# A change to a kernel

A Trainium2 kernel in raw Bass. Each change is traced through the code before it is run; then its result is given, and at the end why.

## The inputs

From the reference program:

~~~python
D_MODEL = 1024
BATCH = 1
SEQ = 256
DEPTH = 2
N_A_LAYERS = DEPTH // 2
N_B_LAYERS = DEPTH - N_A_LAYERS
N_DENSE = (DEPTH + 1) // 2
N_MOE = DEPTH // 2
RMS_EPS = 1e-6
A_HEADS = 4
A_INNER = D_MODEL
A_HEAD_DIM = A_INNER // A_HEADS
A_CONV = 4
A_CHUNK = 64
B_HEADS = 16
B_HEAD_DIM = D_MODEL // B_HEADS
B_KV_GROUPS = 4
B_REP = B_HEADS // B_KV_GROUPS
CMP_LEN = 32
CMP_STRIDE = 16
CMP_HIDDEN = 256
SEL_BLOCK = 64
SEL_TOPN = 16
WINDOW = 512
NSA_Q_BLOCK = 32
FORCED_SCORE = 1e4
FFN_DENSE = 2816
N_EXPERTS = 8
TOP_K = 2
FFN_EXPERT = 3584
FFN_TOKEN_BLOCK = 128
kernel_name = "yoco_mlstm_nsa_moe_block"
_drawn_inputs = setup_inputs
def setup_inputs(seed: int = 0) -> dict:
    key = jax.random.key(seed)
    ks = jax.random.split(key, 24)
    f32 = jnp.float32
    def nrm(k, shape, s):
        return jax.random.normal(k, shape, f32) * s
    D = D_MODEL
    HD = B_HEADS * B_HEAD_DIM
    GD = B_KV_GROUPS * B_HEAD_DIM
    i_bias = nrm(ks[4], (N_A_LAYERS, A_HEADS), 0.1)
    f_bias = jnp.linspace(3.0, 6.0, A_HEADS, dtype=f32)[None, :] + nrm(ks[5], (N_A_LAYERS, A_HEADS), 0.1)
    return {
        "x": nrm(ks[0], (BATCH, SEQ, D), 1.0),
        "norm_mix": 1.0 + nrm(ks[1], (DEPTH, D), 0.02),
        "norm_ffn": 1.0 + nrm(ks[2], (DEPTH, D), 0.02),
        "a_w_in": nrm(ks[3], (N_A_LAYERS, D, 4 * A_INNER + 2 * A_HEADS), D ** -0.5),
        "a_b_gate": jnp.concatenate([i_bias, f_bias], axis=-1),
        "a_conv": nrm(ks[6], (N_A_LAYERS, A_CONV, 2 * A_INNER), A_CONV ** -0.5),
        "a_norm_h": 1.0 + nrm(ks[7], (N_A_LAYERS, A_INNER), 0.02),
        "a_w_out": nrm(ks[8], (N_A_LAYERS, A_INNER, D), A_INNER ** -0.5),
        "norm_kv": 1.0 + nrm(ks[9], (D,), 0.02),
        "b_w_kv": nrm(ks[10], (D, 6 * GD), D ** -0.5),
        "b_cmp_pos": nrm(ks[11], (CMP_LEN, 2, B_HEAD_DIM), 0.02),
        "b_cmp_w1": nrm(ks[12], (2, CMP_LEN * B_HEAD_DIM, CMP_HIDDEN), (CMP_LEN * B_HEAD_DIM) ** -0.5),
        "b_cmp_w2": nrm(ks[13], (2, CMP_HIDDEN, B_HEAD_DIM), CMP_HIDDEN ** -0.5),
        "b_w_q": nrm(ks[14], (N_B_LAYERS, D, HD + 3 * B_HEADS), D ** -0.5),
        "b_b_gate": nrm(ks[15], (N_B_LAYERS, 3 * B_HEADS), 0.02),
        "b_w_out": nrm(ks[16], (N_B_LAYERS, HD, D), HD ** -0.5),
        "f_w_gu": nrm(ks[17], (N_DENSE, D, 2 * FFN_DENSE), D ** -0.5),
        "f_w_down": nrm(ks[18], (N_DENSE, FFN_DENSE, D), FFN_DENSE ** -0.5),
        "m_router": nrm(ks[19], (N_MOE, D, N_EXPERTS), D ** -0.5),
        "m_w_gu": nrm(ks[20], (N_MOE, N_EXPERTS, D, 2 * FFN_EXPERT), D ** -0.5),
        "m_w_down": nrm(ks[21], (N_MOE, N_EXPERTS, FFN_EXPERT, D), FFN_EXPERT ** -0.5),
        "norm_final": 1.0 + nrm(ks[22], (D,), 0.02),
    }
def setup_inputs(seed=0):
    import zlib
    import numpy as np
    out = dict(_drawn_inputs(seed))
    spreads = {}
    factors = {'norm_kv': 2.724, 'b_cmp_pos': 3.321, 'b_b_gate': 5.025, 'norm_final': 2.824}
    for name, (base, spread) in spreads.items():
        noise = np.random.default_rng([zlib.crc32(name.encode()), seed]).standard_normal(out[name].shape)
        drawn = base * np.exp(spread * noise) if base else spread * noise
        out[name] = __import__('jax').numpy.asarray(drawn.astype(out[name].dtype))
    for name, factor in factors.items():
        out[name] = (out[name] * factor).astype(out[name].dtype)
    return out
~~~

## The kernel

This version passes the check below. Parts that the changes do not touch are left out, as marked.

~~~python
import concourse.bass as bass
from concourse import mybir
from contextlib import ExitStack
P = 128
D, T = 1024, 256
NT, KD = T // P, D // P
HA, DA = 4, 256
HB, DB, G, R = 16, 64, 4, 4
NC_, CL, CS = 15, 32, 16
CH = 256
FD, NE, FE = 2816, 8, 3584
EPS = 1e-6
# ... lines 13 to 15 left out
SLOT = 2048
RAW, SPLIT = 7, 4
# ... lines 18 to 21 left out
XW = 2 * 16 * G * NC_ + 12
XM = G * NC_ + 12
AHEAD = 3
SC = 4
TURN = 4
C_GAIN = 0
C_CONV = C_GAIN + 56
# ... lines 29 to 33 left out
WS = 72
C_END = C_WS + KD * WS
def trunk(nc, x, packed, wts, moe, norm_ffn1, norm_final, out):
    F32, FR, I32 = mybir.dt.float32, mybir.dt.float32r, mybir.dt.int32
# ... lines 38 to 41 left out
    def sb(name, shape, dt=F32, at=None):
        size = 4
        for n in shape[1:]:
            size *= n
        if at is None:
            at = edge[0]
            edge[0] = (at + size + 31) // 32 * 32
        return nc.alloc_sbuf_tensor_at(name, list(shape), dt, offset=at), at
    raw, raw_at = sb("raw", [P, RAW, SLOT])
    w_hi, _ = sb("w_hi", [P, SPLIT, SLOT], FR)
    w_lo, _ = sb("w_lo", [P, RAW, SLOT], FR, raw_at)
    xs, _ = sb("xs", [P, NT, D])
    xn, xn_at = sb("xn", [P, NT, D])
    ht_hi, ht_at = sb("ht_hi", [P, KD, T], FR)
    ht_lo, _ = sb("ht_lo", [P, KD, T], FR)
    at_hi, a0 = sb("at_hi", [P, 22 * T], FR)
    at_lo, _ = sb("at_lo", [P, 22 * T], FR)
    arena_end = edge[0]
    sg, sg_at = sb("sg", [P, NT, 512])
    av, _ = sb("av", [P, NT, 512])
    pk, pk_at = sb("pk", [P, C_END])
    ws_hi, _ = sb("ws_hi", [P, KD, WS], FR)
    ws_lo, _ = sb("ws_lo", [P, KD, WS], FR)
    ident, _ = sb("ident", [P, P])
    tri_mask, tri_at = sb("tri_mask", [P, T])
    small, small_at = sb("small", [P, 512])
    sel_oh, _ = sb("sel_oh", [P, NT, P], FR)
    slot_iota, _ = sb("slot_iota", [P, P])
    rows, _ = sb("rows", [4, 8, T], F32, sg_at)
    o = a0
    qk, _ = sb("qk", [P, 16, T], F32, o); o += 16 * T * 4
    va, _ = sb("va", [P, NT, HA, DA + 1], F32, o); o += NT * HA * (DA + 1) * 4
    og, _ = sb("og", [P, NT, D], F32, o); o += NT * D * 4
    wd, _ = sb("wd", [P, HA, 384], F32, o); o += HA * 384 * 4
    pd, _ = sb("pd", [P, 2, 384], F32, o); o += 2 * 384 * 4
    nsel, _ = sb("nsel", [4, HA, P], F32, o); o += HA * P * 4
    assert o <= arena_end
    o = a0
    kt, _ = sb("kt", [P, 2, G, T], F32, o); o += 2 * G * T * 4
    vv, _ = sb("vv", [P, NT, 2, G * DB], F32, o); o += NT * 2 * G * DB * 4
    qt, _ = sb("qt", [P, 8, T], F32, o); o += 8 * T * 4
    ct_at = o
    ct, _ = sb("ct", [P, 2, G, T], F32, o); o += 2 * G * T * 4
    xf_at = o
    xf, _ = sb("xf", [P, XW], F32, o); o += (XW * 4 + 31) // 32 * 32
    hidt, _ = sb("hidt", [P, 2, 2, G * NC_], F32, o); o += 4 * G * NC_ * 4
    vbd, _ = sb("vbd", [P, G, R * DB], F32, o); o += G * R * DB * 4
    kc, _ = sb("kc", [P, G * NC_], F32, o); o += 64 * 4
    dat, _ = sb("dat", [P, NT, T], F32, o); o += NT * T * 4
    att, _ = sb("att", [P, 2, 2, 32], F32, o); o += 128 * 4
    gat, _ = sb("gat", [P, NT, 48], F32, o); o += 96 * 4
    coef, _ = sb("coef", [P, 2, 32], F32, o); o += 64 * 4
    assert o <= arena_end, (o, arena_end)
    xc_hi, _ = sb("xc_hi", [P, XW], FR, ct_at)
    xc_lo, _ = sb("xc_lo", [P, XW], FR, sg_at)
    hid, _ = sb("hid", [G * NC_, 2, CH], F32, small_at)
    sc, _ = sb("sc", [P, SC, 512], F32, xf_at)
    ptg = [sb("pt_even", [P, 4, R, P], F32, sg_at)[0], sb("pt_odd", [P, 4, R, P], F32, ct_at)[0]]
    pc, _ = sb("pc", [P, HB, 32], F32, small_at)
    hg_hi, _ = sb("hg_hi", [P, NT, D], FR, a0 + 28 * P * 4)
    hg_lo, _ = sb("hg_lo", [P, NT, D], FR, a0 + 22 * T * 4 + 28 * P * 4)
    pct, _ = sb("pct", [P, NT, 512], F32, xn_at)
    rows_g, _ = sb("rows_g", [P, D], F32, xn_at)
    y_hi, _ = sb("y_hi", [P, D], FR, xn_at)
    y_lo, _ = sb("y_lo", [P, D], FR, xn_at + D * 4)
    g1b, _ = sb("g1b", [P, D], F32, sg_at)
    gfb, _ = sb("gfb", [P, D], F32, ht_at)
    dcb, dcb_at = sb("dcb", [P, NT, HB, NC_])
    cval, _ = sb("cval", [P, NT, NC_])
    ones, _ = sb("ones", [P, P])
    tri1, _ = sb("tri1", [P, P])
    tri8, _ = sb("tri8", [P, NE, NE])
    selt, _ = sb("selt", [P, 2 * P], FR)
    gcol, _ = sb("gcol", [P, 1])
    iot, _ = sb("iot", [P, NE])
    tab, _ = sb("tab", [1, 32], I32)
    posj, _ = sb("posj", [P, NT, COLS])
    gatej, _ = sb("gatej", [P, NT, COLS])
    consts, _ = sb("consts", [P, 4])
    stats, _ = sb("stats", [P, 64])
    cmx, _ = sb("cmx", [P, 2, HB])
    big8, _ = sb("big8", [P, 2, NT * NE * NE], F32, dcb_at)
    rt, _ = sb("rt", [P, 16, NT * NE])
    picks, _ = sb("picks", [P, 12, NE], F32, dcb_at)
    pwork, _ = sb("pwork", [P, NT, 8, NE], F32, dcb_at + 12 * NE * 4)
# ... lines 127 to 132 stand in the diff
        return ctx.enter_context(nc.semaphore(name))
    landed = [sem(f"landed{i}") for i in range(RAW)]
    s_hi, s_lo, s_used, s_hh = sem("hi_ready"), sem("lo_ready"), sem("slot_used"), sem("half_hi_ready")
# ... lines 136 to 142 left out
    s_xt, s_hth, s_htl = sem("transposed"), sem("ht_hi_ready"), sem("ht_lo_ready")
    s_y, s_xu = sem("y_ready"), sem("x_updated")
    s_gp, s_rows = sem("gate_product"), sem("rows_ready")
    s_sf, s_sfc = sem("small_features"), sem("small_features_copied")
# ... lines 147 to 150 left out
    s_v, s_vc, s_o, s_oc = sem("v_product"), sem("v_copied"), sem("o_product"), sem("o_gated")
# ... lines 152 to 155 left out
    s_kva, s_kvd = sem("kv_copied_act"), sem("kv_copied_dve")
    s_xf, s_xch = sem("blocks_ready"), sem("blocks_hi")
    s_hid, s_hidt, s_hidc = sem("hidden_ready"), sem("hidden_transposed"), sem("hidden_t_copied")
    s_w2, s_kc = sem("compressed"), sem("compressed_copied")
    s_qc = sem("q_copied")
    s_ng, s_ngb, s_nge = sem("nsa_gates"), sem("nsa_gates_biased"), sem("nsa_gates_exp")
# ... lines 162 to 172 left out
    s_gah, s_gal = sem("gathered_hi"), sem("gathered_lo")
    s_gc, s_gates = sem("place_gates_copied"), sem("token_gates_ready")
# ... lines 175 to 181 stand in the diff
        ring = {id(raw): RAW, id(w_lo): RAW}.get(id(buf), SPLIT)
        return buf[:, n % ring, :].rearrange("p (a b) -> p a b", b=b)
# ... lines 184 to 190 left out
    def tile_ready(engine, sem_, c, t, n):
        if t == 0:
            engine.wait_ge(sem_, c + 1)
        else:
            engine.wait_ge(s_used, n + 1)
# ... lines 196 to 199 left out
    def _(sp):
        def load(n, src, base=0, off=0):
            if base or n >= RAW:
                sp.wait_ge(s_used, off + n - RAW + 1)
# ... lines 204 to 304 left out
    def _(act):
        a = nc.scalar.activation
        done = [0]
        def split_to(m):
            while done[0] <= min(m, N0 - 1 + TURN):
                n = done[0]
                act.wait_ge(landed[n % RAW], 16 * (n // RAW + 1))
                if n >= SPLIT:
                    act.wait_ge(s_used, n - SPLIT + 1)
                a(w_hi[:, n % SPLIT, :], raw[:, n % RAW, :], ACT.Copy).then_inc(s_hi, 1)
                done[0] += 1
        def split_half(n, second):
            if not second:
                act.wait_ge(landed[n % RAW], 16 * (n // RAW + 1))
                act.wait_ge(s_used, n - SPLIT + 1)
            w = slice(1024 * second, 1024 * second + 1024)
            a(w_hi[:, n % SPLIT, w], raw[:, n % RAW, w], ACT.Copy).then_inc(s_hi if second else s_hh, 1)
            if second:
                done[0] += 1
        def squares(i, updates=None):
            for t in range(NT):
                if updates is not None:
                    act.wait_ge(s_xu, updates + 2 * (t + 1))
# ... lines 328 to 343 stand in the diff
            a(rows[:, 2, :], rows[:, 2, :], ACT.Exp, scale=-1.0).then_inc(s_ac, 1)
            act.wait_ge(s_ac, 1)
            a(rows[:, 2, :], rows[:, 2, :], ACT.Ln, bias=consts[0:4, 1:2]).then_inc(s_lnd, 1)
        def em_rows():
            act.wait_ge(s_rows, 1)
            a(rows[:, 7, :], rows[:, 6, :], ACT.Exp, scale=-1.0).then_inc(s_rows, 1)
            act.wait_ge(s_cols, 1)
            a(small[:, 16:32], B[5][:, 0:16], ACT.Copy).then_inc(s_colc, 1)
        for s in range(8):
            split_to(s + AHEAD)
            act.wait_ge(s_used, QK0 + s + 1)
            for b in (0, 1):
                blk = 2 * s + b
                a(qk[:, blk, :], B[s % 3][:, b * 256:b * 256 + 256], ACT.Copy,
                  scale=pk[:, C_CONV + 4 * blk + 3:C_CONV + 4 * blk + 4]).then_inc(s_qka, 1)
# ... lines 359 to 363 left out
        for h in range(HA):
            act.wait_ge(s_arg, 2 * h + 2)
            act.wait_ge(s_colc, 1)
            a(wd[:, h, 0:T], wd[:, h, 0:T], ACT.Exp, bias=small[:, 16 + h:17 + h]).then_inc(s_wd, 1)
            a(wd[:, h, T:384], wd[:, h, T:384], ACT.Exp, bias=small[:, 20 + h:21 + h]).then_inc(s_wd, 1)
        for c in range(2):
            split_to(V0 + 2 * c + 1 + AHEAD)
            for t in range(NT):
                tile_ready(act, s_v, c, t, V0 + 2 * c + 1)
                a(va[:, t, 2 * c:2 * c + 2, 0:DA], B[2 + t - 2 * c][:, :].rearrange("p (h d) -> p h d", h=2),
                  ACT.Copy).then_inc(s_vc, 1)
# ... lines 375 to 378 left out
        def head_out(h):
            act.wait_ge(s_den, h + 1)
            for t in range(NT):
                a(xn[:, t, h * DA:(h + 1) * DA], num_banks(h)[t][:, 0:DA], ACT.Copy,
                  scale=stats[:, 52 + t:53 + t]).then_inc(s_hs, 1)
# ... lines 384 to 389 left out
        for h in range(HA):
            split_to(O0 + h + AHEAD)
# ... lines 392 to 394 left out
                o_gate(0)
            if h < 3:
# ... lines 397 to 406 stand in the diff
        def dense_high(c):
            for b in range(2 if c < 5 else 1):
                act_high(B[4 + b][:, :], at_hi[:, (4 * c + 2 * b) * T:(4 * c + 2 * b + 2) * T], 2 * c + b + 1)
        for c in range(6):
            n = FF0 + 4 * c
            width = 512 if c < 5 else 256
            split_to(n + (1 if c < 5 else 0) + AHEAD)
# ... lines 414 to 419 left out
                dense_high(c - 1)
            split_to(n + (3 if c < 5 else 1) + AHEAD)
# ... lines 422 to 429 stand in the diff
            lower = bank[0:64, :].rearrange("p (b t) -> p b t", b=2)
# ... lines 431 to 470 stand in the diff
        def cmp_t(t):
            act.wait_ge(s_ct, t + 1)
            a(pct[:, cmp_tile(t), :], B[7][:, :], ACT.Copy).then_inc(s_ctc, 1)
        def head_exp(n):
            lk = P * (head(n)[0] + 1)
            act.wait_ge(s_ab, n + 1)
            for b in range(2):
                v = sc[:, n % SC, b * lk:(b + 1) * lk]
                a(v, v, ACT.Exp, bias=att[:, 0, b, n:n + 1], accum_out=att[:, 1, b, n:n + 1]).then_inc(s_ae, 1)
        def head_t(n):
# ... lines 481 to 485 left out
            a(ptg[grp % 2][:, 0:blocks, n % R, :], B[(3, 6)[n % 2]][:, 0:blocks * P].rearrange("p (b q) -> p b q", b=blocks),
              ACT.Copy).then_inc(s_atc, 1)
        def group_high(grp):
            t, g = ORDER[grp]
            act.wait_ge(s_av, grp + 1)
            for odd in range(2):
                a(ht_hi[64 * odd:64 * odd + 64, 2 * g:2 * g + 2, t * P:(t + 1) * P],
                  B[4 + grp % 2][0:64, :].rearrange("p (k o q) -> p o k q", k=2, o=2)[:, odd, :, :],
                  ACT.Copy).then_inc(s_aoh, 1)
        head_exp(0)
        for n in range(2 * HB):
            first = sc[:, n % SC, 0:P * (head(n)[0] + 1)]
            act.wait_ge(s_cf, n + 1)
            a(first, first, ACT.Copy, scale=coef[:, 0, n:n + 1]).then_inc(s_sca, 1)
# ... lines 500 to 505 left out
            if n in (4, 12):
# ... lines 507 to 514 stand in the diff
        group_high(2 * G - 1)
        act.dma_start(g1b[:], norm_ffn1.partition_broadcast(P).rearrange("p a d -> p (a d)")).then_inc(s_g1b, 16)
# ... lines 517 to 523 stand in the diff
            act.wait_ge(s_hgx, t + 1)
            a(hg_hi[:, t, :], xn[:, t, :], ACT.Copy).then_inc(s_hgh, 1)
        act.wait_ge(s_le, 1)
        a(rt[:, 2, :], rt[:, 1, :], ACT.Exp).then_inc(s_lex, 1)
        def gathered_rows(n):
            for h in range(2):
                act.wait_ge(s_ga, n + h + 1)
                a(rows_g[:, h * 512:(h + 1) * 512], B[h][:, :], ACT.Copy).then_inc(s_gr, 1)
        def gathered_high(n, width=P):
            for h in range(2):
                act.wait_ge(s_gt, n + h + 1)
                a(ht_hi[:, 2 * h:2 * h + 2, :].rearrange("p k (o t) -> p (k o) t", o=2)[:, :, 0:width],
                  B[4 + h][:, :].rearrange("p (k t) -> p k t", k=4)[:, :, 0:width], ACT.Copy).then_inc(s_gah, 1)
        gathered_rows(0)
        gathered_high(0)
        def job(i, kind):
            nxt = [TURN]
            def split(m):
                while nxt[0] <= m:
                    n = N0 + nxt[0]
                    act.wait_ge(landed[n % RAW], at_job(i, kind, 16 * JOB_SLOTS // RAW, 16 * (n // RAW + 1)))
                    act.wait_ge(s_used, at_job(i, kind, JOB_SLOTS, n - SPLIT + 1))
                    a(w_hi[:, (n + kind * JOB_SLOTS) % SPLIT, :], raw[:, n % RAW, :], ACT.Copy).then_inc(s_hi, 1)
                    nxt[0] += 1
            def used(s):
                act.wait_ge(s_used, at_job(i, kind, JOB_SLOTS, N0 + s + 1))
            def job_high(c):
                act.wait_ge(s_tp, at_job(i, kind, 7, 11 + c + 1))
                a(at_hi[:, 4 * c * P:(4 * c + 4) * P], B[4 + c % 2][:, :], ACT.Copy).then_inc(s_tph, 1)
# ... lines 553 to 555 left out
            def high_b(c):
                act.wait_ge(s_avt, i * 7 + (c + 1))
                a(at_hi[:, 4 * c * P:(4 * c + 4) * P].rearrange("p (k t) -> p k t", k=4)[:, :, 0:CAP_B],
                  avt[:, c % 2, :].rearrange("p (k t) -> p k t", k=4), ACT.Copy).then_inc(s_tph, 1)
# ... lines 560 to 563 left out
            a(gcol[:], B[6][:, 2 * P:2 * P + 1], ACT.Copy).then_inc(s_gc, 1)
# ... lines 565 to 601 left out
            for h in range(2):
# ... lines 603 to 606 left out
                a(y_hi[:, h * 512:(h + 1) * 512], B[2 + h][:, :], ACT.Copy, scale=gcol[:, 0:1]).then_inc(s_yh, 1)
# ... lines 608 to 618 left out
    def _(dve):
        v = nc.vector
        done, ch = [0], [0]
        def split_to(m):
            while done[0] <= min(m, N0 - 1 + TURN):
                n = done[0]
                dve.wait_ge(s_hi, n + 1)
                v.tensor_tensor(w_lo[:, n % RAW, :], raw[:, n % RAW, :], w_hi[:, n % SPLIT, :].bitcast(F32),
                                ALU.subtract).then_inc(s_lo, 1)
                done[0] += 1
        def split_half(n, second):
            dve.wait_ge(s_hi if second else s_hh, n + 1 if second else 1)
            w = slice(1024 * second, 1024 * second + 1024)
            ins = v.tensor_tensor(w_lo[:, n % RAW, w], raw[:, n % RAW, w], w_hi[:, n % SPLIT, w].bitcast(F32), ALU.subtract)
            if second:
                ins.then_inc(s_lo, 1)
                done[0] += 1
# ... lines 636 to 639 left out
        def normed(i):
            for t in range(NT):
# ... lines 642 to 654 stand in the diff
                if n < 3:
                    dve.wait_ge(s_y, 3 * stage + n + 1)
                else:
                    dve.wait_ge(s_used, last_slot + 1)
# ... lines 659 to 662 left out
        v.tensor_tensor(ws_lo[:].rearrange("p k n -> p (k n)"), pk[:, C_WS:C_END],
                        ws_hi[:].rearrange("p k n -> p (k n)").bitcast(F32), ALU.subtract).then_inc(s_wslo, 1)
        ht_low(0, 0)
        def gate_rows():
# ... lines 667 to 669 left out
            v.scalar_tensor_tensor(rows[:, 2, :], rows[:, 1, :], -1.0, rows[:, 1, :], ALU.mult, ALU.max).then_inc(s_lnx, 1)
# ... lines 671 to 750 left out
        def dense_low(c):
            for b in range(2 if c < 5 else 1):
                dve.wait_ge(s_tph, 2 * c + b + 1)
                dst = slice((4 * c + 2 * b) * T, (4 * c + 2 * b + 2) * T)
                v.tensor_tensor(at_lo[:, dst], B[4 + b][:, :], at_hi[:, dst].bitcast(F32), ALU.subtract).then_inc(s_tpl, 1)
        for c in range(6):
            n = FF0 + 4 * c
            width = 512 if c < 5 else 256
            split_to(n + (1 if c < 5 else 0) + AHEAD)
            if c:
                dense_low(c - 1)
            split_to(n + (3 if c < 5 else 1) + AHEAD)
            for t in range(NT):
# ... lines 764 to 767 left out
                v.tensor_tensor(av[:, t, 0:width], sg[:, t, 0:width], B[2 + t][:, 0:width], ALU.mult).then_inc(s_mul, 1)
        dense_low(5)
# ... lines 770 to 776 stand in the diff
                dve.wait_ge(s_kvd, 2 * c + 2)
                dst = xf[:, 960 * c:960 * c + 960].rearrange("p (j n) -> p j n", j=16)
                for g in range(G):
                    src = ct[:, c, g, :]
                    blocks = bass.AP(src.tensor, src.offset, [list(src.ap[0]), [2, 16], [CS, NC_]])
                    pos = pk[:, C_POS + 16 * c:C_POS + 16 * c + 16].rearrange("p (j o) -> p j o", o=1).broadcast_to([P, 16, NC_])
                    ins = v.tensor_tensor(dst[:, :, g * NC_:(g + 1) * NC_], blocks, pos, ALU.add)
                    if g == G - 1:
                        dve.wait_ge(s_dc, ch[0])
                        ins.then_inc(s_xf, 1)
# ... lines 787 to 810 stand in the diff
                            B[2][:, T:T + 2 * WS].rearrange("p (t n) -> p t n", t=2)[:, :, col:col + 24],
                            pk[:, C_BG + 24 * n:C_BG + 24 * n + 24].rearrange("p (o n) -> p o n", o=1)
                            .broadcast_to([P, 2, 24]), ALU.add).then_inc(s_ngb, 1)
        dve.wait_ge(s_nge, 1)
# ... lines 815 to 821 stand in the diff
                dve.wait_ge(s_ct, t)
            p = pc[:, :, 0:NC_]
            step(v.tensor_tensor(p, B[7][:, :].rearrange("p (h n) -> p h n", n=32)[:, :, 0:NC_], dcb[:, cmp_tile(t), :, :], ALU.add))
            step(v.tensor_reduce(cmx[:, 0, :], p, AX.X, ALU.max))
            v.tensor_tensor(p, p, cmx[:, 0, :].rearrange("p (h o) -> p h o", o=1).broadcast_to([P, HB, NC_]),
                            ALU.subtract).then_inc(s_cb, 1)
        def cmp_sums(t):
            dve.wait_ge(s_ce, t + 1)
            p = pc[:, :, 0:NC_]
            step(v.tensor_tensor(p, p, cval[:, cmp_tile(t), :].rearrange("p (o n) -> p o n", o=1).broadcast_to([P, HB, NC_]),
                                 ALU.mult))
            step(v.tensor_reduce(cmx[:, 1, :], p, AX.X, ALU.add))
        def cmp_probs(t):
# ... lines 835 to 839 left out
            v.tensor_tensor(p, p, cmx[:, 1, :].rearrange("p (h o) -> p h o", o=1).broadcast_to([P, HB, NC_]),
                            ALU.mult).then_inc(s_cp, 1)
        def head_bias(n):
# ... lines 843 to 847 left out
            dst = sc[:, n % SC, 0:2 * lk].rearrange("p (b k) -> p b k", b=2)
# ... lines 849 to 852 left out
            v.tensor_reduce(att[:, 0, :, n:n + 1], dst, AX.X, ALU.max, negate=True).then_inc(s_ab, 1)
        def head_scale(n):
# ... lines 855 to 858 left out
            v.tensor_tensor(coef[:, :, n:n + 1], coef[:, :, n:n + 1],
                            gat[:, t, 3 * h + 1:3 * h + 3].rearrange("p (b o) -> p b o", o=1), ALU.mult).then_inc(s_cf, 1)
            dve.wait_ge(s_cf, n + 1)
            last = sc[:, n % SC, lk:2 * lk]
            v.tensor_scalar(last, last, coef[:, 1, n:n + 1], None, ALU.mult).then_inc(s_scd, 1)
        def group_low(grp):
            t, g = ORDER[grp]
            dve.wait_ge(s_aoh, 2 * grp + 2)
            for odd in range(2):
                dst = (slice(64 * odd, 64 * odd + 64), slice(2 * g, 2 * g + 2), slice(t * P, (t + 1) * P))
                v.tensor_tensor(ht_lo[dst], B[4 + grp % 2][0:64, :].rearrange("p (k o q) -> p o k q", k=2, o=2)[:, odd, :, :],
                                ht_hi[dst].bitcast(F32), ALU.subtract).then_inc(s_aol, 1)
# ... lines 871 to 873 left out
        for n in range(2 * HB):
# ... lines 875 to 881 left out
            if n in (2, 10):
                cmp_probs(n // 10)
# ... lines 884 to 890 stand in the diff
        split_to(N0 - 2 + AHEAD)
        residual(2, (0, 1, 2, 7), N0 - 1)
# ... lines 893 to 899 stand in the diff
        def one_hot(j, cap=P):
            for t in range(NT):
# ... lines 902 to 909 left out
        step(v.tensor_copy(L, B[4][:, T:T + NT * WS].rearrange("p (t e) -> p t e", t=NT)[:, :, 64:64 + NE]))
# ... lines 911 to 919 left out
        v.tensor_tensor(r[1], L, r[4][:, :, 0:1].broadcast_to([P, NT, NE]), ALU.subtract).then_inc(s_le, 1)
# ... lines 921 to 924 left out
        for t in range(NT):
            dve.wait_ge(s_hgh, t + 1)
            v.tensor_tensor(hg_lo[:, t, :], xn[:, t, :], hg_hi[:, t, :].bitcast(F32), ALU.subtract).then_inc(s_hgl, 1)
# ... lines 928 to 1028 left out
        def job(i, kind):
# ... lines 1030 to 1037 left out
            def job_low(c):
                dve.wait_ge(s_tph, at_job(i, kind, 7, 11 + c + 1))
                dst = slice(4 * c * P, (4 * c + 4) * P)
# ... lines 1041 to 1096 left out
            for h in range(2):
                dve.wait_ge(s_yh, at_job(i, kind, 2, h + 1))
                v.scalar_tensor_tensor(y_lo[:, h * 512:(h + 1) * 512], B[2 + h][:, :], gcol[:, 0:1],
                                       y_hi[:, h * 512:(h + 1) * 512].bitcast(F32), ALU.mult, ALU.subtract).then_inc(s_yl, 1)
# ... lines 1101 to 1115 left out
        for t in range(NT):
            dve.wait_ge(s_rstd, 4 * NT + t + 1)
            v.scalar_tensor_tensor(xn[:, t, :], xs[:, t, :], stats[:, 18 + t:19 + t], gfb[:], ALU.mult,
                                   ALU.mult).then_inc(s_fin, 1)
    @block.tensor
    def _(pe):
        mm = nc.tensor.matmul
        def mm3(out_, sh, sl, mh, ml, first, last):
            mm(out_, sh, mh, start=first, stop=False)
            mm(out_, sh, ml, start=False, stop=False)
            return mm(out_, sl, mh, start=False, stop=last)
        def wait_slot(n, i=None):
            pe.wait_ge(s_lo, (n if i is None else i * JOB_SLOTS + n) + 1)
        def transposed(p, xn_count, banks=(0, 1, 2, 3)):
            for t in range(NT):
                pe.wait_ge(s_xn, xn_count - NT + t + 1)
                for k in range(KD):
                    ins = nc.tensor.transpose(B[banks[k // 2]][:, (k % 2) * 256 + t * P:(k % 2) * 256 + (t + 1) * P],
                                              xn[:, t, k * P:(k + 1) * P], ident[:])
                    if t == NT - 1 and k % 2:
                        ins.then_inc(s_xt, 1)
        def fresh_k(fresh, k, n=1):
            if fresh is not None:
                pe.wait_ge(s_htl, 8 * fresh + k + n)
        def hth(k, t):
# ... lines 1141 to 1154 stand in the diff
            wait_slot(n)
            for t in range(NT):
                for k in range(nkt):
                    if t == 0:
                        fresh_k(fresh, kt0 + k)
                    ins = mm3(B[banks[t]][:, 0:b], hi(kt0 + k, t), lo(kt0 + k, t), weights(w_hi, n, b)[:, k, :],
                              weights(w_lo, n, b)[:, k, :], first and k == 0, last and k == nkt - 1)
                if last and t == 0:
                    ins.then_inc(sem_, 1)
            ins.then_inc(s_used, 1)
        def down(n, banks, kt0, first, last, hi=hth, lo=htl, fresh=None):
            wait_slot(n)
            fresh_k(fresh, kt0, 2)
# ... lines 1168 to 1176 left out
            ins.then_inc(s_used, 1)
        def small_features(bank, fresh=None):
            for k in range(KD):
                fresh_k(fresh, k)
                ins = mm3(bank[0:WS, 0:T], ws_hi[:, k, :], ws_lo[:, k, :], ht_hi[:, k, :], ht_lo[:, k, :],
                          k == 0, k == KD - 1)
            return ins
        def small_tokens(bank, src):
            for t in range(NT):
                ins = nc.tensor.transpose(bank[:, T + t * WS:T + (t + 1) * WS], src[:, t * P:(t + 1) * P],
                                          ident[0:WS, 0:WS])
            return ins
# ... lines 1189 to 1191 left out
        small_features(B[4], 0).then_inc(s_gp, 1)
# ... lines 1193 to 1211 left out
        def scores(h):
# ... lines 1213 to 1217 left out
            bank = B[4 + h % 2]
# ... lines 1219 to 1264 left out
        for c in range(6):
# ... lines 1266 to 1268 left out
            else:
                pe.wait_ge(s_htl, 18)
# ... lines 1271 to 1288 left out
        pe.wait_ge(s_silu, 12)
        for k in range(11):
# ... lines 1291 to 1312 stand in the diff
            for half in range(2):
                n = W10 + 2 * c + half
                wait_slot(n)
                for j in range(8):
                    jj = 8 * half + j
                    at = 960 * c + 60 * jj
# ... lines 1319 to 1332 stand in the diff
            for hb in range(2):
                mm(B[5][top:top + 64, 0:G * NC_], w2[:, 0, hb, :], hidt[:, 0, hb, :], start=hb == 0, stop=hb == 1)
        for g in range(G):
            for hb in range(2):
# ... lines 1337 to 1352 stand in the diff
                lo = 64 * odd
                g = h // R
                ins = mm(B[7][:, h * 32:h * 32 + NC_], qt[lo:lo + 64, pair, cmp_tile(t) * P:(cmp_tile(t) + 1) * P],
                         kc[lo:lo + 64, g * NC_:(g + 1) * NC_], start=True, stop=True)
# ... lines 1357 to 1366 left out
        def head_scores(n):
            t, h = head(n)
            lk = P * (t + 1)
            lo = 64 * (h % 2)
            if n >= 3:
                pe.wait_ge(s_ab, n - 2)
            mm(B[n % 3][:, 0:2 * lk], qt[lo:lo + 64, h // 2, t * P:(t + 1) * P], kt[lo:lo + 64, :, h // R, 0:lk],
               start=True, stop=True).then_inc(s_as, 1)
        def head_transpose(n):
# ... lines 1376 to 1380 left out
            for b in range(blocks):
                ins = nc.tensor.transpose(B[(3, 6)[n % 2]][:, b * P:(b + 1) * P], sc[:, n % SC, b * P:(b + 1) * P], ident[:])
            ins.then_inc(s_at, 1)
        def group_part(grp, j):
            t, g = ORDER[grp]
# ... lines 1386 to 1391 stand in the diff
            if j < 2 * (t + 1):
                b, k = divmod(j, t + 1)
                mm(bank[0:64, :], vv[:, k, b, g * DB:(g + 1) * DB], ptg[grp % 2][:, j, :, :]
                   .rearrange("p r q -> p (r q)"), start=j == 0, stop=False)
            ins = mm(bank[0:64, j * P:(j + 1) * P], vbd[:, g, j * DB:(j + 1) * DB], pct[:, t, g * P:(g + 1) * P],
# ... lines 1397 to 1399 left out
        pe.wait_ge(s_qc, 4)
        pe.wait_ge(s_ngb, 2)
        for n in range(3):
# ... lines 1403 to 1408 stand in the diff
            if n > R:
                group_part((n - 1) // R - 1, (n - 1) % R)
            if n == 5:
                pe.wait_ge(s_ctc, 1)
# ... lines 1413 to 1418 stand in the diff
        for k in range(4):
            pe.wait_ge(s_aol, 2 * (1 + max(ORDER.index((t, k)) for t in range(NT))))
            down(BO0 + k, (0, 1, 2, 7), 2 * k, k == 0, k == 3)
# ... lines 1422 to 1425 left out
        small_features(B[4], 5).then_inc(s_sf, 1)
        pe.wait_ge(s_sfc, 2)
        small_tokens(B[4], small[0:WS, 0:T]).then_inc(s_lg, 1)
# ... lines 1429 to 1456 left out
        def gu(s, bank, i, kind):
# ... lines 1458 to 1460 left out
            for k in range(4):
                kk = 4 * half + k
                hi = ht_hi[:, kk // 2, (kk % 2) * P:(kk % 2) * P + P]
                if kind == 0:
                    lo = ht_lo[:, kk // 2, (kk % 2) * P:(kk % 2) * P + P]
# ... lines 1466 to 1480 left out
        def job(i, kind):
# ... lines 1482 to 1516 left out
            for d in range(14):
# ... lines 1518 to 1539 left out
                for half in range(2):
                    for k in range(2):
                        kk = 2 * d + k
                        w = slice(half * 512, half * 512 + 512)
                        hi, first, last = at_hi[:, kk * P:(kk + 1) * P], d == 0 and k == 0, d == 13 and k == 1
# ... lines 1545 to 1572 left out
def kernel(**inputs):
# ... lines 1574 to 1594 left out
    packed[:, C_WS:C_END] = ws.reshape(KD, P, WS).transpose(1, 0, 2).reshape(P, KD * WS)
    def kp(w):
        return w.reshape(w.shape[0] // P, P, w.shape[1]).transpose(1, 0, 2)
    w_in, w_o, w_kv = kp(f["a_w_in"][0]), kp(f["a_w_out"][0]), kp(f["b_w_kv"])
    w_q, w_bo = kp(f["b_w_q"][0]), kp(f["b_w_out"][0])
# ... lines 1600 to 1607 left out
    parts = [w_in[:, :, c * 256:(c + 1) * 256] for c in range(8)]
    for c in range(4):
# ... lines 1610 to 1620 stand in the diff
        wts[n].reshape(part.shape)[...] = part
    moe = np.empty((NE, JOB_SLOTS, P, SLOT), np.float32)
# ... lines 1623 to 1634 left out
~~~

## The check

Each version is built for the chip and then run in the instruction-level simulator with its race detector on. The run must end, and the outputs must be finite and agree with the reference within bounds. A version can fail by a data race, a semaphore race, a deadlock, NaN or inf, wrong values, a read of memory that it has not written, or a refusal by the build. The simulator fills memory that was never written with NaN and refuses most reads of bytes that still belong to an earlier tile. The race detector takes semaphore waits and drains, with what follows from them, as order. Queue order serves between TensorE's matmuls and transposes, except in the row-tile case below; on another engine it does not order a compute instruction's write after an earlier compute instruction's read, whatever the distance. It also counts as data races, when nothing orders them, two engines on one PSUM bank and 32-partition quadrant, reads included; two matmuls from different row tiles of one tiling mode into one bank and quadrant; and two Pool instructions in which different Q7 cores both read or both write the same 16 partitions, the cores being counted from each operand's start partition. A wait on an engine's compute instruction covers its earlier compute instructions. Most reads of SBUF or PSUM bytes last written under another tensor's name are refused, padding included.

## Change 1, to the kernel above

~~~diff
--- before.py
+++ after.py
@@ -127,6 +127,8 @@
     sgt, _ = sb("sgt", [P, 2, 4 * CAP_B], F32, pk_at)
     avt, _ = sb("avt", [P, 2, 4 * CAP_B], F32, pk_at + 8 * CAP_B * 4)
     fold, _ = sb("fold", [P, CAP_B], F32, tri_at)
+    hk_hi, _ = sb("hk_hi", [P, KD, T], FR)
+    hk_lo, _ = sb("hk_lo", [P, KD, T], FR)
     assert edge[0] <= nc.sbuf_usable_end, edge[0]
     B = [ctx.enter_context(nc.psum_tensor(f"bank{i}", [P, 512], F32)) for i in range(8)]
     def sem(name):
@@ -175,7 +177,8 @@
     s_sgt, s_avt = sem("gate_t_silu_done"), sem("act_t_done")
     s_yh, s_yl, s_scat, s_fin = sem("y_hi_ready"), sem("y_lo_ready"), sem("scattered"), sem("final_ready")
     QK0, V0, O0, WO0 = 0, 8, 12, 16
-    FF0, DN0, KV0, W10, Q0, BO0, N0 = 20, 42, 53, 59, 63, 67, 71
+    FF0, DN0, KV0, W10, VV0, BO0, N0 = 20, 42, 53, 59, 65, 67, 71
+    Q_SLOT = (57, 58, 63, 64)
     def job_slot(e, s):
         return moe[e, s, :, :].rearrange("e p n -> p (e n)")
     def weights(buf, n, b):
@@ -328,16 +331,18 @@
                 else:
                     act.wait_ge(s_x[t], 16)
                 a(xn[:, t, :], xs[:, t, :], ACT.Square, accum_out=stats[:, 4 * i + t:4 * i + t + 1]).then_inc(s_sq, 1)
-        def ht_high(p, gain, banks=(0, 1, 2, 3)):
+        def ht_high(p, gain, turn, dst=ht_hi, banks=(0, 1, 2, 3)):
             for b in range(4):
-                act.wait_ge(s_xt, 4 * p + b + 1)
+                act.wait_ge(s_xt, 4 * turn + b + 1)
+                if p == 4:
+                    act.wait_ge(s_htl, 24 + 2 * b + 2)
                 for k in (2 * b, 2 * b + 1):
-                    a(ht_hi[:, k, :], B[banks[b]][:, (k % 2) * 256:(k % 2) * 256 + 256], ACT.Copy,
+                    a(dst[:, k, :], B[banks[b]][:, (k % 2) * 256:(k % 2) * 256 + 256], ACT.Copy,
                       scale=pk[:, C_GAIN + 8 * gain + k:C_GAIN + 8 * gain + k + 1]).then_inc(s_hth, 1)
         squares(0)
         act.wait_ge(s_pk, 16)
         a(ws_hi[:].rearrange("p k n -> p (k n)"), pk[:, C_WS:C_END], ACT.Copy).then_inc(s_wshi, 1)
-        ht_high(0, 0)
+        ht_high(0, 0, 0)
         split_to(0)
         def softplus():
             act.wait_ge(s_lnx, 1)
@@ -397,10 +402,10 @@
                 head_out(h)
         split_to(WO0 + AHEAD - 1)
         o_gate(1)
-        ht_high(1, 1)
+        ht_high(1, 1, 1)
         split_to(FF0 - 1 + AHEAD)
         squares(1, 0)
-        ht_high(2, 2)
+        ht_high(2, 2, 2)
         def act_high(bank, dst, n):
             act.wait_ge(s_tp, n)
             a(dst, bank, ACT.Copy).then_inc(s_tph, 1)
@@ -422,8 +427,9 @@
         dense_high(5)
         split_to(KV0 - 1 + AHEAD)
         squares(2, 4)
-        ht_high(3, 3)
-        for i in range(6):
+        ht_high(3, 3, 3, hk_hi)
+        ht_high(4, 4, 3)
+        for i in range(4):
             split_to(KV0 + i + AHEAD)
             act.wait_ge(s_used, KV0 + i + 1)
             bank = B[4 + i % 2]
@@ -431,40 +437,41 @@
             if i < 2:
                 a(ct[0:64, i, 0::2, :], lower, ACT.Copy).then_inc(s_kva, 1)
                 a(ct[64:128, i, 0::2, 0:T - 1], lower[:, :, 1:T], ACT.Copy).then_inc(s_kva, 1)
-            elif i < 4:
+            else:
                 a(kt[0:64, i - 2, 0::2, :], lower, ACT.Copy).then_inc(s_kva, 1)
                 a(kt[64:128, i - 2, 0::2, :], lower, ACT.Copy).then_inc(s_kva, 1)
-            else:
-                a(vv[:, :, i - 4, :], bank[:, :].rearrange("p (t d) -> p t d", t=2), ACT.Copy).then_inc(s_kva, 2)
-            if i == 3:
+            if i == 2:
                 act.wait_ge(s_xf, 2)
                 act.wait_ge(s_const, 3)
                 a(xc_hi[:], xf[:], ACT.Copy).then_inc(s_xch, 1)
-        act.wait_ge(s_used, W10)
-        ht_high(4, 4)
+        def q_copied(i):
+            split_to(Q_SLOT[i] + AHEAD)
+            act.wait_ge(s_used, Q_SLOT[i] + 1)
+            a(qt[:, 2 * i:2 * i + 2, :], B[i % 2][:, :].rearrange("p (b t) -> p b t", b=2), ACT.Copy,
+              scale=DB ** -0.5).then_inc(s_qc, 1)
+        q_copied(0)
+        q_copied(1)
         for c in range(2):
             split_to(W10 + 2 * c + 1 + AHEAD)
             act.wait_ge(s_used, W10 + 2 * c + 2)
             a(hid[:, c, :], B[6 + c][0:G * NC_, 0:CH], ACT.Silu).then_inc(s_hid, 1)
+        act.wait_ge(s_sf, 1)
+        a(sc[0:WS, 2, 0:T], B[2][0:WS, 0:T], ACT.Copy).then_inc(s_sfc, 1)
+        q_copied(2)
         act.wait_ge(s_hidt, 1)
         a(hidt[:].rearrange("p c h n -> p (c h n)"), B[4][:, 0:4 * G * NC_], ACT.Copy).then_inc(s_hidc, 1)
+        act.wait_ge(s_ngb, 2)
+        a(gat[:].rearrange("p t n -> p (t n)"), gat[:].rearrange("p t n -> p (t n)"), ACT.Exp, scale=-1.0).then_inc(s_nge, 1)
+        q_copied(3)
         act.wait_ge(s_w2, 1)
         a(kc[:, 0:G * NC_], B[5][:, 0:G * NC_], ACT.Copy).then_inc(s_kc, 1)
         for r in range(R):
             a(vbd[32 * r:32 * r + NC_, :, r * DB:(r + 1) * DB],
               B[6][0:NC_, 0:G * DB].rearrange("p (g d) -> p g d", g=G), ACT.Copy).then_inc(s_kc, 1)
-        for i in range(4):
-            split_to(Q0 + i + AHEAD)
-            act.wait_ge(s_used, Q0 + i + 1)
-            a(qt[:, 2 * i:2 * i + 2, :], B[i % 2][:, :].rearrange("p (b t) -> p b t", b=2), ACT.Copy,
-              scale=DB ** -0.5).then_inc(s_qc, 1)
-            if i == 1:
-                act.wait_ge(s_sf, 1)
-                a(sc[0:WS, 2, 0:T], B[2][0:WS, 0:T], ACT.Copy).then_inc(s_sfc, 1)
-            if i == 2:
-                act.wait_ge(s_ngb, 2)
-                a(gat[:].rearrange("p t n -> p (t n)"), gat[:].rearrange("p t n -> p (t n)"), ACT.Exp,
-                  scale=-1.0).then_inc(s_nge, 1)
+        split_to(BO0 + 1)
+        def v_copied(i):
+            act.wait_ge(s_used, VV0 + i + 1)
+            a(vv[:, :, i, :], B[4 + i][:, :].rearrange("p (t d) -> p t d", t=2), ACT.Copy).then_inc(s_kva, 2)
         def cmp_exp(t):
             act.wait_ge(s_cb, t + 1)
             a(pc[:, :, 0:NC_], pc[:, :, 0:NC_], ACT.Exp).then_inc(s_ce, 1)
@@ -507,8 +514,10 @@
                 cmp_t(n // 12)
             if n > 2 * R and n % R == 1:
                 group_high(n // R - 2)
+            if n in (2, 3):
+                v_copied(n - 2)
             if n in (24, 26):
-                split_half(BO0 + 3, n == 26)
+                split_half(BO0 + 2, n == 26)
         head_t(2 * HB - 1)
         group_high(2 * G - 2)
         split_to(BO0 + 3)
@@ -517,7 +526,7 @@
         split_to(N0 - 1 + AHEAD)
         squares(3, 8)
         split_to(N0 - 1 + TURN)
-        ht_high(5, 6)
+        ht_high(5, 6, 4)
         act.wait_ge(s_sf, 2)
         a(small[0:WS, 0:T], B[4][0:WS, 0:T], ACT.Copy).then_inc(s_sfc, 1)
         for t in range(NT):
@@ -642,13 +651,13 @@
                 dve.wait_ge(s_rstd, NT * i + t + 1)
                 v.tensor_scalar(xn[:, t, :], xs[:, t, :], stats[:, 4 * i + 2 + t:4 * i + 3 + t], None,
                                 ALU.mult).then_inc(s_xn, 1)
-        def ht_low(p, gain, banks=(0, 1, 2, 3)):
+        def ht_low(p, gain, hi=ht_hi, lo=ht_lo, banks=(0, 1, 2, 3)):
             for b in range(4):
                 dve.wait_ge(s_hth, 8 * p + 2 * b + 2)
                 for k in (2 * b, 2 * b + 1):
-                    v.scalar_tensor_tensor(ht_lo[:, k, :], B[banks[b]][:, (k % 2) * 256:(k % 2) * 256 + 256],
+                    v.scalar_tensor_tensor(lo[:, k, :], B[banks[b]][:, (k % 2) * 256:(k % 2) * 256 + 256],
                                            pk[:, C_GAIN + 8 * gain + k:C_GAIN + 8 * gain + k + 1],
-                                           ht_hi[:, k, :].bitcast(F32), ALU.mult, ALU.subtract).then_inc(s_htl, 1)
+                                           hi[:, k, :].bitcast(F32), ALU.mult, ALU.subtract).then_inc(s_htl, 1)
         def residual(stage, banks, last_slot):
             for n, b in enumerate(banks):
                 t, half = divmod(n, 2)
@@ -770,7 +779,8 @@
         split_to(KV0 - 2 + AHEAD)
         residual(1, (0, 1, 2, 3), KV0 - 1)
         normed(2)
-        ht_low(3, 3)
+        ht_low(3, 3, hk_hi, hk_lo)
+        ht_low(4, 4)
         def token_blocks():
             for c in range(2):
                 dve.wait_ge(s_kva, 2 * c + 2)
@@ -787,24 +797,21 @@
                     else:
                         ins.then_inc(s_dc, 1)
                         ch[0] += 1
-        for i in range(6):
+        for i in range(4):
             split_to(KV0 + i + AHEAD)
-            if i < 4:
-                dve.wait_ge(s_used, KV0 + i + 1)
-                upper = B[4 + i % 2][64:128, :].rearrange("p (b t) -> p b t", b=2)
-                if i < 2:
-                    v.tensor_copy(ct[0:64, i, 1::2, :], upper).then_inc(s_kvd, 1)
-                    v.tensor_copy(ct[64:128, i, 1::2, 0:T - 1], upper[:, :, 1:T]).then_inc(s_kvd, 1)
-                else:
-                    v.tensor_copy(kt[0:64, i - 2, 1::2, :], upper).then_inc(s_kvd, 1)
-                    v.tensor_copy(kt[64:128, i - 2, 1::2, :], upper).then_inc(s_kvd, 1)
-            if i == 2:
+            dve.wait_ge(s_used, KV0 + i + 1)
+            upper = B[4 + i % 2][64:128, :].rearrange("p (b t) -> p b t", b=2)
+            if i < 2:
+                v.tensor_copy(ct[0:64, i, 1::2, :], upper).then_inc(s_kvd, 1)
+                v.tensor_copy(ct[64:128, i, 1::2, 0:T - 1], upper[:, :, 1:T]).then_inc(s_kvd, 1)
+            else:
+                v.tensor_copy(kt[0:64, i - 2, 1::2, :], upper).then_inc(s_kvd, 1)
+                v.tensor_copy(kt[64:128, i - 2, 1::2, :], upper).then_inc(s_kvd, 1)
+            if i == 1:
                 token_blocks()
-            if i == 4:
-                dve.wait_ge(s_xch, 1)
-                v.tensor_tensor(xc_lo[:], xf[:], xc_hi[:].bitcast(F32), ALU.subtract).then_inc(s_xf, 1)
-        ht_low(4, 4)
-        split_to(Q0 + 2 + AHEAD)
+        dve.wait_ge(s_xch, 1)
+        v.tensor_tensor(xc_lo[:], xf[:], xc_hi[:].bitcast(F32), ALU.subtract).then_inc(s_xf, 1)
+        split_to(Q_SLOT[2] + AHEAD)
         dve.wait_ge(s_ng, 1)
         for n, col in enumerate((8, 36)):
             v.tensor_tensor(gat[:, :, 24 * n:24 * n + 24],
@@ -815,7 +822,7 @@
         g96 = gat[:].rearrange("p t n -> p (t n)")
         step(v.tensor_scalar(g96, g96, 1.0, None, ALU.add))
         step(v.reciprocal(g96, g96))
-        split_to(Q0 + 3 + AHEAD)
+        split_to(BO0 + 1)
         def cmp_bias(t):
             dve.wait_ge(s_cs, 2 * t + 2)
             if t:
@@ -884,7 +891,7 @@
             if n > 2 * R and n % R == 2:
                 group_low(n // R - 2)
             if n in (25, 27):
-                split_half(BO0 + 3, n == 27)
+                split_half(BO0 + 2, n == 27)
         group_low(2 * G - 2)
         split_to(BO0 + 3)
         group_low(2 * G - 1)
@@ -893,7 +900,7 @@
         normed(3)
         split_to(N0 - 1 + AHEAD)
         ht_low(5, 6)
-        dve.wait_ge(s_xt, 24)
+        dve.wait_ge(s_xt, 20)
         dve.wait_ge(s_g1b, 16)
         for t in range(NT):
             v.tensor_tensor(xn[:, t, :], xn[:, t, :], g1b[:], ALU.mult).then_inc(s_hgx, 1)
@@ -1141,14 +1148,14 @@
             return ht_hi[:, k, t * P:(t + 1) * P]
         def htl(k, t):
             return ht_lo[:, k, t * P:(t + 1) * P]
-        def features(n, bank, fresh=None):
+        def features(n, bank, fresh=None, hi=ht_hi, lo=ht_lo):
             wait_slot(n)
             for b in range(2):
                 for k in range(KD):
                     if b == 0:
                         fresh_k(fresh, k)
                     ins = mm3(bank[:, b * 256:b * 256 + 256], weights(w_hi, n, 256)[:, k, b * P:(b + 1) * P],
-                              weights(w_lo, n, 256)[:, k, b * P:(b + 1) * P], ht_hi[:, k, :], ht_lo[:, k, :],
+                              weights(w_lo, n, 256)[:, k, b * P:(b + 1) * P], hi[:, k, :], lo[:, k, :],
                               k == 0, k == KD - 1)
             ins.then_inc(s_used, 1)
         def wide(n, b, banks, kt0, nkt, first, last, sem_, hi=hth, lo=htl, fresh=None):
@@ -1291,22 +1298,14 @@
             pe.wait_ge(s_tpl, min(k + 1, 11))
             down(DN0 + k, (0, 1, 2, 3), 2 * k, k == 0, k == 10, ath, atl)
         transposed(3, 8)
-        for i in range(6):
+        for i in range(4):
             if i >= 2:
                 pe.wait_ge(s_kva, 2 * (i - 1))
                 pe.wait_ge(s_kvd, 2 * (i - 1))
-            bank = B[4 + i % 2]
-            n = KV0 + i
-            if i < 4:
-                features(n, bank, None if i else 3)
-            else:
-                wait_slot(n)
-                for t in range(NT):
-                    for k in range(KD):
-                        ins = mm3(bank[:, t * 256:(t + 1) * 256], hth(k, t), htl(k, t), weights(w_hi, n, 256)[:, k, :],
-                                  weights(w_lo, n, 256)[:, k, :], k == 0, k == KD - 1)
-                ins.then_inc(s_used, 1)
-        transposed(4, 8)
+            features(KV0 + i, B[4 + i % 2], None if i else 3, hk_hi, hk_lo)
+        pe.wait_ge(s_htl, 40)
+        for i in range(2):
+            features(Q_SLOT[i], B[i])
         for c in range(2):
             if c == 0:
                 pe.wait_ge(s_xf, 3)
@@ -1319,14 +1318,21 @@
                     ins = mm3(B[6 + c][0:XM, 0:CH], xc_hi[:, at:at + XM], xc_lo[:, at:at + XM],
                               weights(w_hi, n, CH)[:, j, :], weights(w_lo, n, CH)[:, j, :], jj == 0, jj == 15)
                 ins.then_inc(s_used, 1)
+        small_features(B[2]).then_inc(s_sf, 1)
+        pe.wait_ge(s_qc, 1)
+        features(Q_SLOT[2], B[0])
+        pe.wait_ge(s_sfc, 1)
+        small_tokens(B[2], sc[0:WS, 2, 0:T]).then_inc(s_ng, 1)
         pe.wait_ge(s_hid, 2)
-        pe.wait_ge(s_kva, 12)
+        pe.wait_ge(s_kva, 8)
+        pe.wait_ge(s_kvd, 8)
         for c in range(2):
             for hb in range(2):
                 ins = nc.tensor.transpose(B[4][:, (2 * c + hb) * 60:(2 * c + hb) * 60 + 60],
                                           hid[:, c, hb * P:(hb + 1) * P], ident[0:G * NC_, 0:G * NC_])
         ins.then_inc(s_hidt, 1)
-        features(Q0, B[0], 4)
+        pe.wait_ge(s_qc, 2)
+        features(Q_SLOT[3], B[1])
         pe.wait_ge(s_hidc, 1)
         w2 = pk[:, C_W2:C_W2 + 256].rearrange("p (c h d) -> p c h d", c=2, h=2)
         for top in (0, 64):
@@ -1337,16 +1343,15 @@
                 ins = mm(B[6][0:NC_, g * DB:(g + 1) * DB], hidt[:, 1, hb, g * NC_:(g + 1) * NC_], w2[:, 1, hb, :],
                          start=hb == 0, stop=hb == 1)
         ins.then_inc(s_w2, 1)
-        for i in range(1, 4):
-            if i >= 2:
-                pe.wait_ge(s_qc, i - 1)
-            features(Q0 + i, B[i % 2])
-            if i == 1:
-                small_features(B[2]).then_inc(s_sf, 1)
-            if i == 2:
-                pe.wait_ge(s_sfc, 1)
-                small_tokens(B[2], sc[0:WS, 2, 0:T]).then_inc(s_ng, 1)
         pe.wait_ge(s_kc, 5)
+        def values(i, t):
+            n = VV0 + i
+            wait_slot(n)
+            for k in range(KD):
+                ins = mm3(B[4 + i][:, t * 256:(t + 1) * 256], hk_hi[:, k, t * P:(t + 1) * P], hk_lo[:, k, t * P:(t + 1) * P],
+                          weights(w_hi, n, 256)[:, k, :], weights(w_lo, n, 256)[:, k, :], k == 0, k == KD - 1)
+            if t == NT - 1:
+                ins.then_inc(s_used, 1)
         def cmp_scores(t, odd, pairs):
             for pair in pairs:
                 h = 2 * pair + odd
@@ -1386,6 +1391,7 @@
             if j == 0:
                 pe.wait_ge(s_atc, R * (grp + 1))
                 pe.wait_ge(s_ctc, 1 if t == FIRST_T else 2)
+                pe.wait_ge(s_kva, 12)
                 if grp >= 2:
                     pe.wait_ge(s_aol, 2 * (grp - 1))
             bank = B[4 + grp % 2]
@@ -1403,6 +1409,8 @@
             head_scores(n)
         cmp_scores(0, 0, range(HB // 2))
         cmp_scores(0, 1, range(HB // 2))
+        for t in range(NT):
+            values(0, t)
         for n in range(2 * HB):
             if n + 3 < 2 * HB:
                 head_scores(n + 3)
@@ -1413,6 +1421,8 @@
             if n in (5, 6):
                 cmp_scores(1, n - 5, range(HB // 2))
             head_transpose(n)
+            if n < 2:
+                values(1, n)
             if n in (3, 11):
                 cmp_transpose(n // 11)
         group_part(2 * G - 2, R - 1)
@@ -1610,11 +1620,13 @@
         parts += [w_in[:, k:k + 4, 2 * D + c * 512:2 * D + (c + 1) * 512] for k in (0, 4)]
     parts += [w_o[:, 2 * k:2 * k + 2, :] for k in range(4)]
     parts += gated(w_gu, w_dn, FD)
-    parts += [w_kv[:, :, b * 256:(b + 1) * 256] for b in (0, 1, 2, 4, 3, 5)]
+    parts += [w_kv[:, :, b * 256:(b + 1) * 256] for b in (0, 1, 2, 4)]
+    parts += [w_q[:, :, c * 256:(c + 1) * 256] for c in (0, 1)]
     for c in range(2):
         w1 = kp(f["b_cmp_w1"][c])
         parts += [w1[:, j:j + 8, :] for j in (0, 8)]
-    parts += [w_q[:, :, c * 256:(c + 1) * 256] for c in range(4)]
+    parts += [w_q[:, :, c * 256:(c + 1) * 256] for c in (2, 3)]
+    parts += [w_kv[:, :, b * 256:(b + 1) * 256] for b in (3, 5)]
     parts += [w_bo[:, 2 * k:2 * k + 2, :] for k in range(4)]
     wts = np.empty((len(parts), P, SLOT), np.float32)
     for n, part in enumerate(parts):
~~~

### Trace

1. Hunks in order.
- New SBUF `hk_hi`, `hk_lo`, [128,8,256] float32r.
- Slots: `VV0`=65, `Q_SLOT`=(57,58,63,64).
- ACT `ht_high` gains `turn`, `dst` and an `s_htl` wait for p=4; passes 3 and 4 both read B0..B3.
- ACT KV loop has 4 trips; `xc_hi` moves to i=2.
- ACT order: q0, q1, Silus, `sc` copy of B2, q2, `hidt`, `gat` Exp, q3, `kc`/`vbd`, `split_to(68)`.
- `v_copied` at heads 2 and 3 (B4, B5 to `vv`, `s_kva`); `split_half` moves to slot 69; `ht_high(5, 6, 4)`.
- DVE mirrors these; `s_xt` wait 24 becomes 20.
- PE drops `transposed(4, 8)`, reorders q, W1 and small features, adds `values`, and waits `s_kva` 12 in `group_part`.
- Host reorders `parts`.

2. Space and slots. Growth is 2 × 8192 = 16384 bytes per partition. The allocations up to `ws_lo` need `C_END`, whose terms are left out, as are `COLS` and the usable end, so the total cannot be formed. Host order from 53: kv(0,1,2,4) = 53–56, q0,q1 = 57,58, W1 = 59–62, q2,q3 = 63,64, kv(3,5) = 65,66, `w_bo` = 67–70. This matches the constants and the PE order of `s_used` increments.

3. `s_xt`. Four `transposed` calls give 16; `turn`=3 waits 13..16 for both passes. The last call now ends at 20, matching `ht_high(5, 6, 4)` (17..20) and `dve.wait_ge(s_xt, 20)`. The removed `transposed(4, 8)` carried only `s_xn` waits already met by `transposed(3, 8)`.

4. Do ACT and DVE meet on B0..B3 in passes 3 and 4? ACT pass 4, bank b, waits `s_htl` ≥ 26+2b, reached when DVE ends pass 3 on bank b (24 earlier increments plus 2b+2). DVE pass 4 waits `s_hth` ≥ 34+2b, after ACT's pass 4 on that bank. Each bank sees ACT, DVE, ACT, DVE in semaphore order. `hk_hi` is written by ACT and `hk_lo` by DVE before `fresh_k(3, k)` (`s_htl` ≥ 25+k) lets PE read. Writing `ht_hi` in pass 4 follows `s_xt` ≥ 13, a PE instruction later than the FFN reads. PE overwrites B0, B1 only after `pe.wait_ge(s_htl, 40)`.

5. KV loop and deadlock. ACT i=2 waits `s_xf` ≥ 2; DVE gives it at its i=1, needing `s_hi` ≥ 58 (`split_to(57)`, done by ACT at i=1) and `s_kva` ≥ 4. DVE's wait `s_xch` ≥ 1 follows `split_to(59)`, which ACT issues at i=3 after `xc_hi`; slot 59 needs `s_used` ≥ 56, PE's i=2 trip. PE W1 waits `s_xf` ≥ 3, so `xc_lo` and `xc_hi` are ready. No cycle forms. `xc_hi` overlays `ct`; its write follows `s_xf` ≥ 2, the last block reads.

6. Splits through the W1 and q region. ACT: q0 splits to 60, q1 to 61, c=0 to 63 (needs `s_used` 60), c=1 to 65 (needs 62), q2 to 66 (63), q3 to 67 (64), then 68 (65). Each is met by PE work that needs only earlier slots. DVE `split_to(66)` needs `s_hi` ≥ 67 from `q_copied(2)`, before ACT's `s_ngb` wait; DVE then waits `s_ng`, which PE gives after `s_sfc` ≥ 1. DVE `split_to(68)` follows `s_nge`, and ACT splits 67, 68 after giving it. `done` stands at 69 on both engines, so `split_half(69)` fits; it needs `s_used` ≥ 66, from `values(0, 1)`. Slot 70 needs 67, from `values(1, 1)`.

7. Does the `sc` copy land on `xf` while it is read? The copy into `sc` slot 2 covers bytes 4096–5120 of `xf`. `s_sf` ≥ 1 comes from PE after `s_xf` ≥ 3, so the DVE and ACT reads are complete. `small_features(B[2])` reads `ht_hi`/`ht_lo` after `s_htl` ≥ 40, which also frees B2.

8. Bank reuse. B0 for q2 waits `s_qc` ≥ 1, B1 for q3 waits ≥ 2. The B4 transposes wait `s_kva` 8 and `s_kvd` 8, final counts of four trips; those also cover B5's KV readers. B5 and B6 for W2 follow `s_hidc` ≥ 1, later on ACT than the Silus. `values` writes B4 and B5 after `pe.wait_ge(s_kc, 5)`, which covers the `hidt` and `kc` copies. ACT reads B2 before PE's `small_tokens` by `s_sfc`; DVE's B2 read precedes `head_scores(2)` by `s_ngb` ≥ 2.

9. `vv`. `v_copied(0)` waits `s_used` ≥ 66, `v_copied(1)` ≥ 67; `s_kva` goes 8, 10, 12, and `group_part` at j=0 (first at n=5) waits 12 before reading `vv` or writing B4/B5. `values(1, 1)` comes after `head_transpose(1)`, earlier than ACT's head 3, so the wait is met. `values(1, 0)` and `values(1, 1)` each start their own group in B5, the first finished before the second starts; `head_transpose` uses B3 and B6.

10. Removed waits: does anything still order `cmp_scores(0, …)` after the `gat` work? `gat` is read on DVE after `s_nge`, on its own chain, and is unaffected. `hid` overlays `small`/`pc`; DVE writes `pc` after `s_cs`, which follows the `hid` transposes on PE.

11. Removed `act.wait_ge(s_used, W10)` guarded `ht_hi` against the KV matmuls; those now read `hk_*`, so it has nothing left to guard.

12. Moved `xc_hi` read of `xf`: ACT reads all `XW` columns, the 12 pad columns behind `s_const` ≥ 3, kept in the line. The DVE read follows `s_xch`.

13. Does `q_copied(0)` write `qt` over live bytes? `qt` has its own arena range; the write follows `s_used` ≥ 58, after the down matmuls that read `at_hi`/`at_lo`.

14. Do the W1 matmuls into B6/B7 and Silu reads overlap? ACT reads B6 after `s_used` ≥ 61 while PE writes B7; ACT reads B7 after 63 while PE writes B2. Different banks. In KV trips ACT takes partitions 0–63 and DVE 64–127, different quadrants.

15. PE reads of `w_lo` and the reload of `raw`: slot 65 and 66 are now released late, during attention. SP loads of 72 and 73 wait `s_used` ≥ 66, 67, and ACT's next splits past 70 come after attention. Lines 204–304 are left out. In `v_copied(0)` at head 2, ACT reads B4 while PE may write B5 in `values(1, ·)`: separate banks. `ptg[1]` overlays `xc_hi`, written after `s_at`, later than W1 on PE.

16. One count remains: the first DVE call `ht_low(0, 0)` and calls in left-out lines keep two arguments; whether any left-out caller passes `banks` by position or calls `features` differently cannot be seen. The printed `ht_high(1, 1, 1)` passes none.

17. Weighing. No printed line gives an unordered access or a wait cycle. The riskiest new access is `values` writing B4/B5 and `group_part` reusing them; `s_kc` ≥ 5 and `pe.wait_ge(s_kva, 12)` close it. The open risk is the 16 KiB growth against `nc.sbuf_usable_end`, which cannot be summed, then waits in left-out lines. The forecast is a pass.

Verdict before the run: it passes the check (chance of passing: 66 in 100).

### Result

The version passed the check. It also gave the right result on a Trainium2 chip.

## Why change 1 passed

A near version failed with a data race:

~~~text
PsumBankConflict: PSUM bank conflict (core 0): DVE READ(bank0) and the earlier Activation READ(bank0) both use PSUM bank 0, partitions 0-31, and nothing orders them: the earlier instruction is Activation instruction #172 and engine DVE is only synchronized with Activation instructions through #164.
Prior Instruction I-1947 : ACT Activation out=[dt.float32r@ht_hi_54_set+256:[[2048, 128], [1, 256]]] in=[dt.float32@bank0_set+256:[[512, 128], [1, 256]], 0, dt.float32@pk_60_set+33:[[1034, 128], [1, 1]], 0] func=ActivationFunctionType.Copy  update:S[ht_hi_ready]++1
[cut]
~~~

From that version to this one:

~~~diff
--- before.py
+++ after.py
@@ -335,4 +335,6 @@
             for b in range(4):
                 act.wait_ge(s_xt, 4 * turn + b + 1)
+                if p == 4:
+                    act.wait_ge(s_htl, 24 + 2 * b + 2)
                 for k in (2 * b, 2 * b + 1):
                     a(dst[:, k, :], B[banks[b]][:, (k % 2) * 256:(k % 2) * 256 + 256], ACT.Copy,
~~~

The change drops `transposed(4, 8)`, so passes 3 and 4 both read one transposed result in B0..B3, and each bank is read by ACT, DVE, ACT, DVE. Both ACT passes wait on the same `s_xt` values, 13..16. Without another wait, ACT's pass 4 could read a bank while DVE's `ht_low(3, 3, hk_hi, hk_lo)` reads it.

`act.wait_ge(s_htl, 24 + 2 * b + 2)` closes this: 24 increments precede pass 3, so 26 marks the end of DVE's pass-3 reads of B0. DVE's pass 4 then waits `s_hth` ≥ 34+2b. The version before the change also read each bank from both engines, but once per transpose, ordered by `dve.wait_ge(s_hth, 8 * p + 2 * b + 2)`.

The near version lacks the new wait. Its message names I-1947, writing `ht_hi_54_set+256` with scale `pk_60_set+33`, which is gain 4, k=1 (8×4+1): pass 4 on bank 0. The DVE instruction is not named; it is likely the pass-3 read, which waits only `s_hth` ≥ 26.

The rule comes from the check and from the Trainium skill, "PSUM — Partial Sum Buffer": two engines on one bank and quadrant collide, reads against reads included. The message agrees with it. The near version on a chip: not run.

The trace in hindsight. Step 4 decided it: it asked whether ACT and DVE meet on B0..B3 and closed it with `s_htl` ≥ 26+2b and `s_hth` ≥ 34+2b. Steps 2, 15 and 16 rested on left-out lines and said so; step 12 took the pad write behind `s_const` on trust, step 10 leaned on the left-out increments of `s_cs` (its wait in `cmp_bias` is printed), and step 15 on the left-out wait for `s_at`. The result settles that the 16384 bytes of growth fit, that the late release of slots 65 and 66 forms no cycle with the loads, and that the left-out callers accept the new signatures.

To carry over. When a change lets two ACT/DVE passes share one PSUM result in place of a fresh transpose, list the readers of each bank and quadrant in order and find what orders each pair of consecutive readers on different engines (here a semaphore wait), reads against reads included.
